# A change to a kernel

A Trainium2 kernel in raw Bass. Each change is traced through the code before it is run; then its result is given, and at the end why.

## The inputs

From the reference program:

~~~python
D_MODEL = 1024
BATCH = 1
SEQ = 256
DEPTH = 2
CHUNK = 64
N_META = 16
N_PAD = CHUNK - N_META
N_MIXERS = 2
RMS_EPS = 1e-6
L2_EPS = 1e-6
GDN_QK_HEADS = 8
GDN_V_HEADS = 16
GDN_HEAD_DIM = 128
GDN_CONV = 4
GDN_KEY_DIM = GDN_QK_HEADS * GDN_HEAD_DIM
GDN_VAL_DIM = GDN_V_HEADS * GDN_HEAD_DIM
GDN_QKV_DIM = 2 * GDN_KEY_DIM + GDN_VAL_DIM
GDN_IN = GDN_QKV_DIM + GDN_VAL_DIM + 2 * GDN_V_HEADS
ML_HEADS = 4
ML_QK_DIM = 128
ML_V_DIM = 256
ML_GATE_CAP = 15.0
ML_QK_TOT = ML_HEADS * ML_QK_DIM
ML_V_TOT = ML_HEADS * ML_V_DIM
ML_IN = 2 * ML_QK_TOT + 2 * ML_V_TOT + 2 * ML_HEADS
FFN_DIM = 2816
FFN_CONV = 3
N_GDN_LAYERS = (DEPTH + 1) // 2
N_ML_LAYERS = DEPTH // 2
MEM_LEN = 256
POOL_GROUPS = 4
POOL_WINDOWS = (2, 4, 8, 16)
POOL_WIDTH = D_MODEL // 2
POOL_GC = POOL_WIDTH // POOL_GROUPS
N_HEADS = 8
HEAD_DIM = 64
ATTN_WIDTH = N_HEADS * HEAD_DIM
IDX_HEADS = 8
IDX_DIM = 64
TOPK_MAX = 256
Q_BLOCK = 128
ATTN_SCALE = HEAD_DIM ** -0.5
MEM_HEADS = 4
MEM_HEAD_DIM = 128
def setup_inputs(seed=0):
    out = dict(first_inputs(seed))
    for name, value in second_inputs(seed + 1).items():
        if name != "x":
            out[name + "_2"] = value
    return out
def setup_inputs(seed=0):
    import zlib
    import numpy as np
    out = dict(_drawn_inputs(seed))
    spreads = {}
    factors = {'ffn_conv_b': 3.852,
     'norm_g_2': 7.088,
     'pool_scale_2': 8.0,
     'mem_norm_g_2': 8.0,
     'rel_bias_2': 2.898}
    for name, (base, spread) in spreads.items():
        noise = np.random.default_rng([zlib.crc32(name.encode()), seed]).standard_normal(out[name].shape)
        drawn = base * np.exp(spread * noise) if base else spread * noise
        out[name] = __import__('jax').numpy.asarray(drawn.astype(out[name].dtype))
    for name, factor in factors.items():
        out[name] = (out[name] * factor).astype(out[name].dtype)
    return out
~~~

## The kernel

This version passes the check below. Parts that the changes do not touch are left out, as marked.

~~~python
from contextlib import ExitStack
import numpy as np
import concourse.bass as bass
from concourse import mybir
F32 = mybir.dt.float32
F32R = mybir.dt.float32r
ALU = mybir.AluOpType
ACT = mybir.ActivationFunctionType
AX = mybir.AxisListType.X
D = 1024
KD = 8
T = 272
TT = [(0, 16), (16, 128), (144, 128)]
NF = 22
NEG = -1e30
MARK = -3e38
UNIT = 1024
SLAB = 2 * UNIT
NSLOT = 3
NSPLIT = 5
NUNIT = 412
AHEAD = 4
EPS = 1e-6
VEC = [("norm_w", 64), ("gconv", 128), ("fconv", 264), ("fb", 88), ("gnw", 1), ("mnw", 8), ("ng2", 16),
       ("mg2", 16), ("psc", 8), ("fg2", 8), ("alog", 16), ("dtb", 16), ("gb", 2), ("eps", 1), ("eps128", 1),
       ("one", 1), ("invc", 64)]
VOFF = {}
NV = 0
# ... lines 29 to 31 left out
LV = [1, 2, 4, 8, 16, 32, 64]
CST = [("ident", 128), ("U", 128), ("NM", T), ("lm", 128 * len(LV)), ("ones", 128), ("adm", 384)]
COFF = {}
NC_ = 0
# ... lines 36 to 38 left out
class Queues:
    def __init__(self, ctx, nc):
        self.names = ["pe", "act", "dve", "pool", "sp"]
        self.sem = {e: ctx.enter_context(nc.semaphore(f"s_{e}")) for e in self.names}
        self.count = {e: 0 for e in self.names}
        self.items = {e: [] for e in self.names}
        self.on_sig = []
    def put(self, e, fn, *waits, sig=True):
        need, todo = [], list(waits)
        while todo:
            w = todo.pop(0)
            if isinstance(w, tuple) and len(w) == 2 and isinstance(w[1], int):
                need.append(w)
            else:
                todo[:0] = w
        if sig:
            self.count[e] += 1
        self.items[e].append((need, fn, self.sem[e] if sig else None))
        return (self.sem[e], self.count[e])
    def now(self):
        return [(self.sem[e], self.count[e]) for e in ("pe", "act", "dve", "pool") if self.count[e]]
    def emit(self, e, eng):
        seen = {}
        for need, fn, sem in self.items[e]:
            for s, v in need:
                if seen.get(id(s), 0) < v:
                    eng.wait_ge(s, v)
                    seen[id(s)] = v
            ins = fn(eng)
            if sem is not None:
                ins.then_inc(sem, 1)
class Banks:
    def __init__(self, aps):
        self.aps, self.free, self.idle = aps, [[] for _ in aps], list(range(len(aps)))
    def get(self):
        i = self.idle.pop(0)
        return i, self.aps[i], self.free[i]
    def put(self, i, *toks):
        self.free[i] = list(toks)
        self.idle.append(i)
def build(nc, arr, dbg=None):
    plan = []
    with ExitStack() as ctx:
        q = Queues(ctx, nc)
        def sb(name, shape, dt=F32):
            return ctx.enter_context(nc.sbuf_tensor(name, shape, dt))
# ... lines 85 to 89 left out
        hsT = sb("hsT", [128, KD, T])
        aH = sb("aH", [128, KD, T], F32R)
        aL = sb("aL", [128, KD, T], F32R)
        mixT = sb("mixT", [128, KD, T])
# ... lines 94 to 98 left out
        ARENA = 22040
# ... lines 100 to 102 left out
        psum = [ctx.enter_context(nc.psum_tensor(f"ps{i}", [128, 512], F32)) for i in range(8)]
        st_banks = Banks(psum[0:1])
        fg = Banks(psum[1:3])
        bg = Banks(psum[3:8])
        s_ld = ctx.enter_context(nc.semaphore("s_ld"))
        s_x = ctx.enter_context(nc.semaphore("s_x"))
        s_out = ctx.enter_context(nc.semaphore("s_out"))
        s_rb = ctx.enter_context(nc.semaphore("s_rb"))
        s_mw = ctx.enter_context(nc.semaphore("s_mw"))
        s_ml = ctx.enter_context(nc.semaphore("s_ml"))
        s_r1 = ctx.enter_context(nc.semaphore("s_r1"))
        s_r2 = ctx.enter_context(nc.semaphore("s_r2"))
        s_mem = ctx.enter_context(nc.semaphore("s_mem"))
        s_slot = [ctx.enter_context(nc.semaphore(f"s_slot{i}")) for i in range(NSLOT)]
        s_dbg = ctx.enter_context(nc.semaphore("s_dbg"))
        ndbg = [0]
        top = [0]
        def reset(at=0):
            top[0] = at
        def al(*shape, r=False, at=None):
            n = 1
            for s in shape:
                n *= s
            o = top[0] if at is None else at
            v = (arenaR if r else arena)[:, o:o + n]
            if at is None:
                top[0] += n
            assert o + n <= ARENA, o + n
            if len(shape) == 2:
                v = v.rearrange("p (a b) -> p a b", a=shape[0])
            elif len(shape) == 3:
                v = v.rearrange("p (a b c) -> p a b c", a=shape[0], b=shape[1])
            return v
        def C(name, a=0, n=None):
            o = COFF[name] + a
            return cst[:, o:o + (n if n is not None else dict(CST)[name] - a)]
        def V(name, i, p=128, n=1):
            o = VOFF[name] + i
            return vec[0:p, o:o + n]
        ident, U, NM, ones = C("ident"), C("U"), C("NM"), C("ones")
        plan_at = {"u": -1, "col": UNIT}
        split_tok = []
        unit_end = {}
        modes = ["ad"]
        def split(u):
            s, n = u // 2, u % NSPLIT
            raw = ring[:, s % NSLOT, (u % 2) * UNIT:(u % 2 + 1) * UNIT]
            arrived = (s_slot[s % NSLOT], 16 * (s // NSLOT + 1))
            free = unit_end[u - NSPLIT] if u >= NSPLIT else []
            md = modes[u % len(modes)]
            eh, el = {"a": "act", "d": "dve"}[md[0]], {"d": "dve", "p": "pool"}[md[1]]
            th = cp(splitH[:, n, :], raw, arrived, free, e=eh)
            tl = tt(splitL[:, n, :], raw, splitH[:, n, :].bitcast(F32), ALU.subtract, th, e=el)
            split_tok.append([th, tl])
        def prefetch(u):
            while len(split_tok) < min(u + 1, NUNIT):
                split(len(split_tok))
        def take(n, key):
            if plan_at["col"] == UNIT:
                plan_at["u"] += 1
                plan_at["col"] = 0
                prefetch(plan_at["u"] + AHEAD - 1)
            u, c = plan_at["u"], plan_at["col"]
            if c >= UNIT // 2:
                prefetch(u + AHEAD)
            assert c + n <= UNIT
            plan_at["col"] += n
            plan.append((u // 2, (u % 2) * UNIT + c, n, key))
            x = u % NSPLIT
            return (splitH[:, x, c:c + n], splitL[:, x, c:c + n], split_tok[u] if c == 0 else [],
                    u if plan_at["col"] == UNIT else None)
        def mm(out, lhsT, rhs, start, stop, *w, sig=False):
            return q.put("pe", lambda e: e.matmul(out, lhsT, rhs, start=start, stop=stop), *w, sig=sig)
        def mm3(out, blk, x, start, stop, *w, sig=False, flip=False, last=True):
            h, l, tok, end = blk
            end = end if last else None
            pairs = [(h, x[0]), (h, x[1]), (l, x[0])]
            for n, (a, b) in enumerate(pairs):
                if flip:
                    a, b = b, a
                t = mm(out, a, b, start and n == 0, stop and n == 2, tok if n == 0 else [], list(w) if n == 0 else [],
                       sig=(sig or end is not None) and n == 2)
            if end is not None:
                unit_end[end] = t
            return t
        def mmf(out, lhs, rhs, start, stop, *w, sig=False):
            mm(out, lhs[0].bitcast(F32), rhs, start, False, *w)
            return mm(out, lhs[1].bitcast(F32), rhs, False, stop, sig=sig)
        def tr(out, in_, *w, sig=False):
            n = in_.shape[0]
            return q.put("pe", lambda e: e.transpose(out, in_, ident[0:n, 0:n]), *w, sig=sig)
        def act(out, in_, f, *w, bias=0.0, scale=1.0, accum=None):
            return q.put("act", lambda e: e.activation(out, in_, f, bias=bias, scale=scale, accum_out=accum), *w)
        def tt(out, a, b, op, *w, e="dve"):
            return q.put(e, lambda g: g.tensor_tensor(out, a, b, op), *w)
        def ts(out, a, s1, op0, *w, s2=None, op1=None):
            if op1 is None:
                return q.put("dve", lambda g: g.tensor_scalar(out, a, s1, None, op0), *w)
            return q.put("dve", lambda g: g.tensor_scalar(out, a, s1, s2, op0, op1), *w)
        def stt(out, a, s, b, op0, op1, *w):
            return q.put("dve", lambda g: g.scalar_tensor_tensor(out=out, in0=a, scalar=s, in1=b, op0=op0, op1=op1), *w)
        def cp(out, a, *w, e="dve"):
            if e == "act":
                return q.put("act", lambda g: g.activation(out, a, ACT.Copy), *w)
            return q.put(e, lambda g: g.tensor_copy(out, a), *w)
        def parts(hi, lo, src, *w, eh="act", el="dve"):
            th = cp(hi, src, *w, e=eh)
            return [th, tt(lo, src, hi.bitcast(F32), ALU.subtract, th, e=el)]
        def rcp(out, a, *w):
            return q.put("dve", lambda g: g.reciprocal(out, a), *w)
        def bc(ap, n):
            p, a = ap.shape
            return ap.unsqueeze(2).broadcast_to([p, a, n])
        def bcm(ap, n):
            p, a = ap.shape
            return ap.unsqueeze(1).broadcast_to([p, n, a])
        def dump(name, ap, *w):
            if dbg is None or name not in dbg:
                return
            shape = list(ap.shape)
            o = nc.dram_tensor("dbg_" + name, shape, F32, kind="ExternalOutput").ap()
            ndbg[0] += 1
            n = ndbg[0]
            q.put("pool", lambda e: e.dma_start(o, ap).then_inc(s_dbg, 16), q.now(), sig=False)
            for e in ("pe", "act", "dve", "pool"):
                q.put(e, lambda g: g.wait_ge(s_dbg, 16 * n), sig=False)
        gens = []
        def step():
            while gens:
                try:
                    next(gens[0])
                    return
                except StopIteration:
                    gens.pop(0)
        def drain():
            while gens:
                step()
        def dense(key, cols, K, rhs, n, w, evac, steps=1):
            at = [(x + 1) * K // steps - 1 for x in range(steps)]
            for m, c0 in enumerate(cols):
                i, b, free = fg.get()
                for k in range(K):
                    t = mm3(b[:, 0:n], take(128, (*key, k * 128, c0, 128)), rhs(k), k == 0, k == K - 1,
                            (w[k] if isinstance(w, dict) else w) if m == 0 else [], free if k == 0 else [], sig=k == K - 1)
                    if k == K - 1:
                        fg.put(i, *evac(m, b, t))
                    for _ in range(at.count(k)):
                        step()
        class Stats:
            def __init__(self, n, buf=None, w=()):
                self.n, self.k, self.late = n, 0, []
                self.buf, self.w = sq if buf is None else buf, list(w)
                self.i, self.b, self.free = st_banks.get()
            def square(self, ap, tok):
                k = self.k
                self.k += 1
                if k % 4 == 3:
                    t = tt(self.buf[:, k, 0:self.n], ap, ap, ALU.mult, tok, self.w, e="pool")
                else:
                    t = act(self.buf[:, k, 0:self.n], ap, ACT.Square, tok, self.w)
                self.late.append((k, t))
            def add(self, keep=0):
                while len(self.late) > keep:
                    k, t = self.late.pop(0)
                    self.t = mm(self.b[:, 0:self.n], ones, self.buf[:, k, 0:self.n], k == 0, k == KD - 1, t, self.free,
                                sig=k == KD - 1)
            def end(self):
                self.add()
                nst[0] += 1
                r = rsts[nst[0] % 2]
                t = act(ssr[:, 0:self.n], self.b[:, 0:self.n], ACT.Sqrt, self.t, rfree, bias=V("eps", 0), scale=1.0 / D)
                st_banks.put(self.i, t)
                t = rcp(r[:, 0:self.n], ssr[:, 0:self.n], t)
                rfree[:] = [t]
                return r[:, 0:self.n], t
        def norm_to(src, n, g, gi, stats, skip=0):
            r, t = stats.end()
            r = r[:, skip:skip + n]
            ta = {}
            for k in range(KD):
                t1 = stt(sq[:, k, 0:n], src[:, k, :], V(g, gi + k), r, ALU.mult, ALU.mult, t)
                ta[k] = parts(aH[:, k, 0:n], aL[:, k, 0:n], sq[:, k, 0:n], t1, el="pool" if k % 2 else "dve")
            return ta
        def both(h, l, n=T):
            return lambda k: (h[:, k, 0:n], l[:, k, 0:n])
        rhsA = both(aH, aL)
        def mix_out(key, K, rhs, w, steps=1):
            st = Stats(T)
            def evac(m, b, t):
                t = cp(mixT[:, m, :], b[:, 0:T], t)
                st.square(mixT[:, m, :], t)
                st.add(1)
                return [t]
            dense(key, [128 * m for m in range(KD)], K, rhs, T, w, evac, steps)
            return st
        def add_norm(g, gi, st):
            r, t = st.end()
            st2 = Stats(T)
            for k in range(KD):
                t1 = stt(mixT[:, k, :], mixT[:, k, :], V(g, gi + k), r, ALU.mult, ALU.mult, t)
                t1 = tt(hsT[:, k, :], hsT[:, k, :], mixT[:, k, :], ALU.add, t1)
                st2.square(hsT[:, k, :], t1)
                st2.add(1)
            return st2
        def narrow(key, c0, n, banks_, w):
            i, b, free = banks_.get()
            for k in range(KD):
                t = mm3(b[:, 0:w], take(128, (*key, "pad", k * 128, c0, n)), (aH[:, k, 0:w], aL[:, k, 0:w]), k == 0, k == KD - 1,
                        ta[k], free, sig=k == KD - 1)
            return i, b, t
        reset()
        xt = al(3, D)
        q.put("sp", lambda e: e.dma_start(xt[0:16, 0, :], arr["meta_tokens"]).then_inc(s_x, 16), sig=False)
        for c in (1, 2):
            src = arr["x"][0, (c - 1) * 128:c * 128, :]
            q.put("sp", lambda e, c=c, src=src: e.dma_start(xt[:, c, :], src).then_inc(s_x, 16), sig=False)
        q.put("sp", lambda e: e.dma_start(cst[:, :], arr["cst"]).then_inc(s_ld, 16), sig=False)
        q.put("sp", lambda e: e.dma_start(vec[:, :], arr["vec"]).then_inc(s_ld, 16), sig=False)
        LD, XL = (s_ld, 32), (s_x, 48)
        st = Stats(T)
        for k in range(KD):
            i, b, free = fg.get()
            for c, (o, P) in enumerate(TT):
                t = tr(b[:, o:o + P], xt[0:P, c, k * 128:(k + 1) * 128], LD, XL, free, sig=c == 2)
            t = cp(hsT[:, k, :], b[:, 0:T], t)
            fg.put(i, t)
            st.square(hsT[:, k, :], t)
            st.add(1)
        ta = norm_to(hsT[:, :, :], T, "norm_w", 0, st)
        reset()
        oT = al(16, T)
# ... lines 334 to 337 left out
        BETA, G_, NG, EG, NEG_EG, EKT, EGL = range(7)
        def GS(c, n, P, h=0, m=16):
            return gs[0:P, c, n * 16 + h:n * 16 + h + m]
# ... lines 341 to 348 left out
        def gates():
            i, b, t = narrow(("gdn_w_in", 0), 6144, 32, bg, T)
            t = cp(gT[0:32, :], b[0:32, 0:T], t)
            bg.put(i, t)
            te = act(nea, V("alog", 0, 128, 16), ACT.Exp)
            yield
            i, b, free = bg.get()
            for c, (o, P) in enumerate(TT):
                t2 = tr(b[0:P, c * 32:(c + 1) * 32], gT[0:32, o:o + P], t, free, sig=c == 2)
            yield
# ... lines 359 to 401 left out
        W = []
# ... lines 403 to 405 left out
        S = fsq[:, 1088:1600].rearrange("p (a b) -> p a b", a=4)
# ... lines 407 to 409 left out
        RB = [dict(zip(("vn", "vs", "oo", "rr"), first))] + \
# ... lines 411 to 417 left out
        def pump():
            while live:
                for _ in range(len(live)):
                    x = live.pop(0)
                    try:
                        idle = next(x)
                    except StopIteration:
                        break
                    live.append(x)
                    if not idle:
                        break
                yield
        def start(x):
            live.append(x)
            if not gens:
                gens.append(pump())
        def banks(n):
            while len(bg.idle) < n:
                yield True
# ... lines 437 to 450 left out
        def core(g, par, tin):
            qk = qkT[g % 3]
            Q, K = qk[:, 0:2, :], qk[:, 2:4, :]
# ... lines 454 to 718 left out
        for ph in range(5):
# ... lines 720 to 732 left out
            late = []
            def evac(m, b, t):
                for f in late:
                    f()
                late.clear()
                kind, x = tiles[m]
                if kind < 3:
                    if kind == 2:
                        while vtdone[0] < ph:
                            step()
                    dst = qkT[ph % 3][:, m, :] if m < 4 else vT[:, m - 4, :]
                    t1 = act(dst, b[:, 0:T], ACT.Copy, t, wait if m < 4 else list(vTfree), scale=V("gconv", 4 * x + 3))
                    for d in range(1, 4):
                        t1 = stt(dst[:, d:T], b[:, 0:T - d], V("gconv", 4 * x + 3 - d), dst[:, d:T], ALU.mult, ALU.add, t1)
                    tap[m] = t1
                    if m % 4 == 3:
                        full = qkT[ph % 3][:, :, :] if m == 3 else vT[:, :, :]
                        late.append(lambda: tq.append(act(full, full, ACT.Silu, [tap[n] for n in range(m - 3, m + 1)])))
                    return [t1]
                gz = x // 4
                if gz == 2:
                    while vtdone[0] < 4:
                        step()
                buf = vT if gz == 2 else szT
                tap[x] = cp(buf[:, x % 4, :], b[:, 0:T], t, list(vTfree) if gz == 2 else list(szfree), e="act" if x % 2 else "dve")
                if x % 4 == 3:
                    def gate():
                        t2 = act(buf[:, :, :], buf[:, :, :], ACT.Silu, [tap[n] for n in range(x - 3, x + 1)])
                        if gz == 3:
                            tz3.append(t2)
                            return
                        while gz not in gdone:
                            step()
                        for h, e in ((0, "dve"), (2, "pool")):
                            o_ = oT[:, 4 * gz + h:4 * gz + h + 2, :]
                            szfree.append(tt(o_, o_, buf[:, h:h + 2, :], ALU.mult, t2, gdone[gz], e=e))
                    late.append(gate)
                return [tap[x]]
            dense(("gdn_w_in", 0), [(4096 if kd == 3 else 0) + 128 * x for kd, x in tiles], KD, rhsA, T, ta, evac, steps=6)
            for f in late:
                f()
            if ph == 0:
                drain()
            if ph < 4:
                start(core(ph, par, tq))
        drain()
        top[0] = 16 * T
        oH, oL = al(16, T, r=True), al(16, T, r=True)
        tend = q.now()
        tos = {}
        for g in range(4):
            x = slice(4 * g, 4 * g + 4)
            t = parts(oH[:, x, :], oL[:, x, :], oT[:, x, :], tend, el="pool" if g == 3 else "dve")
            tos.update({k: t for k in range(4 * g, 4 * g + 4)})
        st = add_norm("norm_w", 8, mix_out(("gdn_w_out", 0), 16, both(oH, oL), tos))
        dump("hs_a", hsT[:, :, :])
        def ffn_area():
            reset()
            return al(NF, T, r=True), al(NF, T, r=True), [al(T) for _ in range(6)]
        def ffn(layer, st, fH, fL, ct):
            fence = q.now()
            ta = norm_to(hsT[:, :, :], T, "norm_w", layer * 32 + 16, st)
            cfr = [fence] * 6
            hold = {}
            tap = {}
            tact = {}
            cols = []
            for j in range(NF):
                cols += [128 * j, 128 * (NF + j)]
            def evac(m, b, t):
                x = cols[m] // 128
                s = m % 6
                wi = layer * 132 + 3 * x
                t1 = act(ct[s], b[:, 0:T], ACT.Identity, t, cfr[s], scale=V("fconv", wi + 2), bias=V("fb", layer * 44 + x))
                for d in (1, 2):
                    t1 = stt(ct[s][:, d:T], b[:, 0:T - d], V("fconv", wi + 2 - d), ct[s][:, d:T], ALU.mult, ALU.add, t1)
                tap[m] = t1
                later(m - 1)
                return [t1]
            def later(m):
                s, j = m % 6, m // 2
                if m < 0:
                    return
                if m % 2 == 0:
                    hold[m] = act(ct[s], ct[s], ACT.Silu, tap[m])
                    if m >= 2:
                        x = (m - 1) % 6
                        cfr[x] = cfr[x - 1] = tact[j - 1] = parts(fH[:, j - 1, :], fL[:, j - 1, :], ct[x], hold[m - 1], fence,
                                                                  el="pool")
                else:
                    hold[m] = tt(ct[s], ct[s - 1], ct[s], ALU.mult, tap[m], hold[m - 1], e="pool")
                    if j == NF - 1:
                        tact[j] = parts(fH[:, j, :], fL[:, j, :], ct[s], hold[m], fence, el="pool")
            dense(("ffn_w_up", layer), cols, KD, rhsA, T, ta, evac)
            later(2 * NF - 1)
            return add_norm("norm_w", layer * 32 + 24, mix_out(("ffn_w_down", layer), NF, both(fH, fL), tact))
        area = ffn_area()
        rrep = al(8, 511)
        relb = al(8)
        hot = al(511)
        scr = nc.dram_tensor("rel_scratch", [8, 128, 511], F32, kind="Internal").ap()
        def rel_bias(fence):
            q.put("pool", lambda e: e.dma_start(relb[0:32, :], arr["rel_bias_2"]).then_inc(s_rb, 16), fence, sig=False)
            q.put("pool", lambda e: e.dma_start(hot[0:32, :], arr["hot"]).then_inc(s_rb, 16), sig=False)
            for _ in range(4):
                yield
            tl = []
            for h in range(8):
                i, b, free = bg.get()
                t = mm(b[:, 0:511], relb[0:32, h:h + 1].broadcast_to([32, 128]), hot[0:32, :], True, True, (s_rb, 32), free,
                       sig=True)
                yield
                t = cp(rrep[:, h, :], b[:, 0:511], t, fence)
                bg.put(i, t)
                tl.append(t)
            q.put("pool", lambda e: e.dma_start(scr.rearrange("h p n -> p h n"), rrep).then_inc(s_r1, 16), tl, sig=False)
        gens.append(rel_bias(q.now()))
        st = ffn(0, st, *area)
        drain()
        dump("hs_b", hsT[:, :, :])
        fence = q.now() + [(s_r1, 16)]
        ta = norm_to(hsT[:, :, :], T, "norm_w", 32, st)
        reset()
        mq = al(4, T)
        mk = al(4, T)
        mv = al(8, T)
        og = al(8, T)
        vt = al(3, 4, 257)
        li = al(T)
        lf = al(T)
        bb = al(T)
        cc = al(T)
        MM = al(T)
        mrow = al(T)
        ctok = al(3, 4)
        mtok = al(3, 4)
        WD = [al(4, T - o) for o, P in TT]
        ed = [al(T), al(T)]
        hh = [al(4, 256) for _ in range(2)]
        hT = mixT
        hH, hL = al(8, T, r=True), al(8, T, r=True)
        f8 = al(3, 6, 4)
        gb15 = al(2)
        tgb = ts(gb15[0:4, :], V("gb", 0, 4, 2), 1.0 / 15, ALU.mult, fence)
        ib, b, t = narrow(("ml_w_in", 0), 3072, 4, fg, T)
        ib2, b2, t2 = narrow(("ml_w_in", 0), 3076, 4, fg, T)
        t1 = act(li[0:4, :], b[0:4, 0:T], ACT.Tanh, t, fence, tgb, scale=1.0 / 15, bias=gb15[0:4, 0:1])
        t2 = act(lf[0:4, :], b2[0:4, 0:T], ACT.Tanh, t2, fence, scale=1.0 / 15, bias=gb15[0:4, 1:2])
        fg.put(ib, t1)
        fg.put(ib2, t2)
        t2 = act(lf[0:4, :], lf[0:4, :], ACT.Exp, t2, scale=-15.0)
        t2 = act(lf[0:4, :], lf[0:4, :], ACT.Ln, t2, bias=V("one", 0, 4))
        t2 = ts(lf[0:4, :], lf[0:4, :], -1.0, ALU.mult, t2)
        tb = q.put("dve", lambda g: g.memset(cc[0:4, :], 0.0), fence)
        tb = q.put("dve", lambda g: g.tensor_tensor_scan(bb[0:4, :], lf[0:4, :], cc[0:4, :], 0.0, ALU.add, ALU.add), t2, tb)
        tc = stt(cc[0:4, :], li[0:4, :], 15.0, bb[0:4, :], ALU.mult, ALU.subtract, tb, t1)
        tM = q.put("dve", lambda g: g.tensor_tensor_scan(MM[0:4, :], cc[0:4, :], cc[0:4, :], 0.0, ALU.max, ALU.max), tc)
        tm_ = tt(mrow[0:4, :], bb[0:4, :], MM[0:4, :], ALU.add, tM)
        tones = q.put("pool", lambda g: g.memset(vt[:, :, :, 256:257], 1.0), fence)
        mtk = {}
        def ml_evac(m, b, t):
            if m < 4:
                t2 = act(mq[:, m, :], b[:, 0:T], ACT.Copy, t, fence, scale=128.0 ** -0.5)
            elif m < 8:
                t2 = cp(mk[:, m - 4, :], b[:, 0:T], t, fence)
            elif m < 16:
                t2 = cp(mv[:, m - 8, :], b[:, 0:T], t, fence, e="act" if m % 2 else "dve")
            else:
                t2 = act(og[:, m - 16, :], b[:, 0:T], ACT.Sigmoid, t, fence)
            mtk[m] = t2
            return [t2]
        thl = {}
        def ml_core():
# ... lines 906 to 950 left out
            def products(ci):
                oi, Pi = TT[ci]
                F = lambda n: f8[0:Pi, ci, n, :]
                ts_ = []
                for h in range(4):
# ... lines 956 to 963 left out
                    bg.put(i, t3)
                    ts_ += [t1, t2]
                    yield
                if ci == 0:
# ... lines 968 to 971 left out
                t = tt(F(4), F(4), F(2), ALU.mult, t)
                t = act(F(4), F(4), ACT.Sqrt, t, bias=V("eps", 0, Pi), scale=1.0 / 256)
                t = rcp(F(5), F(4), t)
                tf[ci] = tt(F(5), F(5), F(2), ALU.mult, t)
# ... lines 976 to 978 left out
            def back(ci):
                oi, Pi = TT[ci]
                tn = []
                for h in range(4):
                    x = hh[ci % 2][0:Pi, h, :]
                    f = f8[0:Pi, ci, 5, h:h + 1]
                    tn.append(act(x, x, ACT.Copy, tf[ci], scale=f) if h % 2 else ts(x, x, f, ALU.mult, tf[ci]))
                yield
                for h in range(4):
                    while 17 + 2 * h not in mtk:
                        yield
                    i, b, free = bg.get()
# ... lines 991 to 993 left out
                    for x in range(2):
                        t3 = stt(hT[:, 2 * h + x, oi:oi + Pi], b[:, x * Pi:(x + 1) * Pi], V("mnw", 2 * h + x),
                                 og[:, 2 * h + x, oi:oi + Pi], ALU.mult, ALU.mult, t, mtk[16 + 2 * h + x], fence)
                    bg.put(i, t3)
                    if ci == 2:
                        t3 = parts(hH[:, 2 * h:2 * h + 2, :], hL[:, 2 * h:2 * h + 2, :], hT[:, 2 * h:2 * h + 2, :], t3, fence)
                        thl[2 * h] = thl[2 * h + 1] = t3
                    yield
            yield from products(0)
            yield from products(1)
            yield from back(0)
            yield from products(2)
            yield from back(1)
            yield from back(2)
        cols = [128 * m for m in range(24)]
        dense(("ml_w_in", 0), cols[:8], KD, rhsA, T, ta, ml_evac)
        gens.append(ml_core())
        dense(("ml_w_in", 0), cols[8:], KD, rhsA, T, ta, lambda m, b, t: ml_evac(8 + m, b, t), steps=3)
        drain()
        st = add_norm("norm_w", 40, mix_out(("ml_w_out", 0), KD, both(hH, hL), thl))
        dump("hs_c", hsT[:, :, :])
        N = 256
        xT = hsT[:, :, 16:T]
        area = ffn_area()
        memx = al(2, D)
        memN = al(KD, N)
        mst = al(8)
        YB = ARENA - 16 * N
        assert top[0] <= YB
        mH0, mL0 = al(KD, N, r=True, at=YB), al(KD, N, r=True, at=YB + KD * N)
        mscr = nc.dram_tensor("mem_scratch", [128, KD, N], F32, kind="Internal").ap()
        tmem = {}
        def memory(fence):
            for x in range(2):
                src = arr["mem_2"][0, x * 128:(x + 1) * 128, :]
                q.put("pool", lambda e, x=x, src=src: e.dma_start(memx[:, x, :], src).then_inc(s_mem, 16), fence, sig=False)
            for _ in range(4):
                yield
            tq = []
            junk = memN.rearrange("p a b -> p (a b)")
            for x in range(2):
                t = act(junk[:, x * D:(x + 1) * D], memx[:, x, :], ACT.Square, (s_mem, 32), fence, accum=mst[:, x:x + 1])
                t = act(mst[:, 2 + x:3 + x], mst[:, x:x + 1], ACT.Sqrt, t, bias=V("eps", 0), scale=1.0 / D)
                t = rcp(mst[:, 4 + x:5 + x], mst[:, 2 + x:3 + x], t)
                tq.append(ts(memx[:, x, :], memx[:, x, :], mst[:, 4 + x:5 + x], ALU.mult, t))
                yield
            tl = []
            for k in range(KD):
                i, b, free = bg.get()
                for x in range(2):
                    t = tr(b[:, x * 128:(x + 1) * 128], memx[:, x, k * 128:(k + 1) * 128], tq, free, sig=x == 1)
                yield
                t = cp(memN[:, k, :], b[:, 0:N], t, fence)
                bg.put(i, t)
                tl.append(t)
            q.put("pool", lambda e: e.dma_start(mscr, memN).then_inc(s_mw, 16), tl, sig=False)
            for k in range(KD):
                t = ts(memN[:, k, :], memN[:, k, :], V("mg2", k), ALU.mult, (s_mw, 16))
                tmem[0, k] = parts(mH0[:, k, :], mL0[:, k, :], memN[:, k, :], t, fence)
                yield
        gens.append(memory(q.now()))
        st = ffn(1, st, *area)
        drain()
        dump("hs_d", hsT[:, :, :])
        bgs, bg2 = Banks(psum[3:6]), Banks(psum[6:8])
        bgs.free, bg2.free = bg.free[0:3], bg.free[3:5]
        assert len(bg.idle) == 5
        bg = bgs
        reset()
        bias0 = al(8, 128)
        bias1 = al(8, 256)
        mark = top[0]
        def skew(base, W_):
            a = scr[0:8, 0:128, 0:W_]
            return bass.AP(a.tensor, base, [[510, 128], [128 * 511, 8], [1, W_]])
        fence = q.now()
        q.put("pool", lambda e: e.dma_start(bias0, skew(255, 128)).then_inc(s_r2, 16), (s_r1, 16), fence, sig=False)
        q.put("pool", lambda e: e.dma_start(bias1, skew(127, 256)).then_inc(s_r2, 16), sig=False)
        tbias = (s_r2, 32)
        rhsN = both(aH, aL, N)
        for l in range(2):
            fence = q.now()
            if l == 0:
                ta = norm_to(xT, N, "ng2", 0, st, 16)
            else:
                ta = norm_to(xT, N, "ng2", 8, st)
            reset(mark)
            ikT = al(N)
            iqT = al(4, N)
            iw = al(2, 8)
            iwT = rl0 = al(N)
            acc = al(N)
            rl = [rl0, al(N)]
            bmx = [al(N), al(N)]
            mx8 = al(8)
            madd = [al(128), al(N)]
            m1 = top[0]
            aqT = al(4, N)
            akT = al(4, N)
            avt = al(2, 512)
            Lg = [al(N), al(N)]
# ... lines 1095 to 1108 left out
            mH1, mL1 = al(KD, N, r=True, at=m2), al(KD, N, r=True, at=m1)
            zz, pool_z = mixT[:, 0:4, 0:N], mixT[:, 4:8, 0:N]
            tk = {}
            def to(name, dst, f=ACT.Copy, w=()):
                def evac(m, b, t):
                    if f == ACT.Copy and m % 2 == 0:
                        tk[name, m] = cp(dst[:, m, :], b[:, 0:N], t, fence, w)
                    else:
                        tk[name, m] = act(dst[:, m, :], b[:, 0:N], f, t, fence, w)
                    return [tk[name, m]]
                return evac
            def four(name, dst, c0, f=ACT.Copy, steps=1, w=()):
                dense(("w_in_2", l), [c0 + 128 * m for m in range(4)], KD, rhsN, N, ta, to(name, dst, f, w), steps=steps)
                return [tk[name, m] for m in range(4)]
            def tokens(name, h, lo, key, c0, dst, w):
                ib = [fg.get() for _ in range(2)]
                for k in range(KD):
                    blk = take(512, (*key, k * 128, c0, 512))
                    for x in range(2):
                        sl = slice(x * 128, (x + 1) * 128)
                        t = mm3(ib[x][1][:, :], blk, (h[:, k, sl], lo[:, k, sl]), k == 0, k == KD - 1, w[k], ib[x][2],
                                sig=k == KD - 1, flip=True, last=x == 1)
                        if k == KD - 1:
                            tk[name, x] = cp(dst[:, x, :], ib[x][1][:, :], t, fence, e="act" if x else "dve")
                    if k % 2:
                        step()
                for x in range(2):
                    fg.put(ib[x][0], tk[name, x])
            tm = {k: tmem[l, k] for k in range(KD)}
            dense(("w_mem_kv_2", l), [128 * m for m in range(4)], KD, both(mH, mL, N), N, tm, to("mk", mkT))
            tokens("mv", mH, mL, ("w_mem_kv_2", l), 512, mvt, tm)
            i, b, free = fg.get()
            for k in range(KD):
                t = mm3(b[:, 0:N], take(128, ("w_in_2", l, "dup", k * 128, 3584, 64)), rhsN(k), k == 0, k == KD - 1, ta[k], free,
                        sig=k == KD - 1)
            tik = cp(ikT, b[:, 0:N], t, fence)
            fg.put(i, tik)
            i, b, t = narrow(("w_in_2", l), 3648, 8, fg, N)
            t = act(iwT[0:8, :], b[0:8, 0:N], ACT.Copy, t, fence, scale=(64.0 ** -0.5) * (8.0 ** -0.5))
            fg.put(i, t)
            tiq = four("iq", iqT, 3072)
            i, b, free = fg.get()
            for x in range(2):
                t2 = tr(b[:, x * 8:x * 8 + 8], iwT[0:8, x * 128:(x + 1) * 128], t, free, sig=x == 1)
            tiw = cp(iw[:, :, :], b[:, 0:16].rearrange("p (a b) -> p a b", a=2), t2, fence)
            fg.put(i, tiw)
            def half(ap, h):
                return ap[64 * (h % 2):64 * (h % 2) + 64]
            def index():
                prev = fence
                rfree = [fence, fence]
                for x, Wd in ((0, 128), (1, 256)):
                    a0 = C("adm", 0, 128) if x == 0 else C("adm", 128, 256)
                    ta_ = cp(acc[:, 0:Wd], a0, prev)
                    for h in range(8):
                        i, b, free = bg.get()
                        t = mm(b[:, 0:Wd], half(iqT, h)[:, h // 2, x * 128:(x + 1) * 128], half(ikT, h)[:, 0:Wd], True, True,
                               tiq, tik, free, sig=True)
                        tr_ = act(rl[h % 2][:, 0:Wd], b[:, 0:Wd], ACT.Relu, t, rfree[h % 2])
                        bg.put(i, tr_)
                        ta_ = stt(acc[:, 0:Wd], rl[h % 2][:, 0:Wd], iw[:, x, h:h + 1], acc[:, 0:Wd], ALU.mult, ALU.add, tr_,
                                  ta_, tiw)
                        rfree[h % 2] = [ta_]
                        yield
                    t = ta_
                    for r in range(8):
                        t = q.put("dve", lambda g, n=Wd: g.max(mx8, acc[:, 0:n]), t)
                        t = q.put("dve", lambda g, n=Wd: g.match_replace(acc[:, 0:n], mx8, acc[:, 0:n], MARK), t)
                        if r % 3 == 2:
                            yield
                    t = ts(madd[x], acc[:, 0:Wd], MARK, ALU.not_equal, t, s2=NEG, op1=ALU.mult)
                    tk["madd", x] = t
                    prev = [t]
            gens.append(index())
            four("aq", aqT, 1024, steps=3)
            four("ak", akT, 1536, steps=3)
            tokens("av", aH, aL, ("w_in_2", l), 2048, avt, ta)
            def softmax_pv(x, h, nb, pi, t, vtok_, vcols, tv_, bo, freeo):
                yield from banks(1)
# ... lines 1188 to 1200 left out
            def turns(*chains):
                chains = list(chains)
                while chains:
                    c = chains.pop(0)
                    try:
                        next(c)
                    except StopIteration:
                        continue
                    chains.append(c)
                    yield
# ... lines 1211 to 1344 left out
                    def evac_g(m_, b, t):
                        tk["g"] = act(gate[s2], b[:, 0:N], ACT.Sigmoid, t, gfree[s2])
                        return [tk["g"]]
                    def evac_b(m_, b, t):
                        if br == 0:
                            t2 = tt(sq[:, m, 0:N], b[:, 0:N], gate[s2], ALU.mult, t, tk["g"])
                            tmg[m] = t2
                        else:
                            t2 = tt(pbuf[s2], b[:, 0:N], gate[s2], ALU.mult, t, tk["g"], pfree[s2])
                            tmg[m] = tt(sq[:, m, 0:N], sq[:, m, 0:N], pbuf[s2], ALU.add, t2, tmg[m], e="pool")
                            pfree[s2] = [tmg[m]]
                            if br == 2:
                                tmg[m] = parts(gH[:, m, :], gL[:, m, :], sq[:, m, 0:N], tmg[m], tbr)
                        gfree[s2] = [t2]
                        return [t2]
# ... lines 1360 to 1365 left out
            if l == 0:
                q.put("pool", lambda e: e.dma_start(sq[:, :, 0:N], mscr).then_inc(s_ml, 16), list(tmg.values()), sig=False)
                def regain(tall=tall, mH1=mH1, mL1=mL1):
                    for _ in range(4):
                        yield
                    for k in range(KD):
                        t = ts(sq[:, k, 0:N], sq[:, k, 0:N], V("mg2", 8 + k), ALU.mult, (s_ml, 16), tall)
                        tmem[1, k] = parts(mH1[:, k, :], mL1[:, k, :], sq[:, k, 0:N], t, tall)
                        if k % 2:
                            yield
                gens.append(regain())
            def evac_x(m, b, t):
                t2 = tt(xT[:, m, :], b[:, 0:N], xT[:, m, :], ALU.add, t)
                st.square(xT[:, m, :], t2)
                st.add(1)
                return [t2]
# ... lines 1382 to 1389 left out
        for x in range(2):
# ... lines 1391 to 1397 left out
            dst = arr["out"][0, x * 128:(x + 1) * 128, :]
            q.put("act", lambda e, x=x, dst=dst: e.dma_start(dst, fin[:, x, :]).then_inc(s_out, 16), q.now(), sig=False)
        q.put("act", lambda e: e.wait_ge(s_out, 32), sig=False)
        if ndbg[0]:
            q.put("pool", lambda e: e.wait_ge(s_dbg, 16 * ndbg[0]), sig=False)
        assert plan_at["u"] + 1 == NUNIT and plan_at["col"] == UNIT, (plan_at["u"] + 1, plan_at["col"])
        nslab = (NUNIT + 1) // 2
        wst = nc.dram_tensor("wst", [nslab, 128, SLAB], F32, kind="ExternalInput").ap()
        block = ctx.enter_context(nc.Block())
        @block.gpsimd
        def _(eng):
            q.emit("pool", eng)
        @block.scalar
        def _(eng):
            q.emit("act", eng)
        @block.vector
        def _(eng):
            q.emit("dve", eng)
        @block.tensor
        def _(eng):
            q.emit("pe", eng)
        @block.sync
        def _(eng):
            q.emit("sp", eng)
            seen = {}
            for s in range(nslab):
                if s >= NSLOT:
                    for u in (2 * (s - NSLOT), 2 * (s - NSLOT) + 1):
                        sem, v = split_tok[u][1]
                        if seen.get(id(sem), 0) < v:
                            eng.wait_ge(sem, v)
                            seen[id(sem)] = v
                eng.dma_start(ring[:, s % NSLOT, :], wst[s]).then_inc(s_slot[s % NSLOT], 16)
# ... lines 1431 to 1435 left out
    def put(name, a, off=0):
        c[:a.shape[0], COFF[name] + off:COFF[name] + off + a.shape[1]] = a
# ... lines 1438 to 1448 left out
def buckets():
    rel = np.arange(511) - 255
    n = np.abs(rel)
    large = 8 + (np.log(np.maximum(n, 1) / 8.0) / np.log(128.0) * 8).astype(np.int64)
    large = np.minimum(large, 15)
    bucket = np.where(rel > 0, 16, 0) + np.where(n < 8, n, large)
    return ((np.arange(32)[:, None] == bucket[None, :]) * 1.0).astype(np.float32)
def vectors(a):
    v = np.zeros((128, NV), np.float32)
    def put(name, x):
        v[:x.shape[0], VOFF[name]:VOFF[name] + x.shape[1]] = x
    def feat(x):
        return np.asarray(x).reshape(-1, 128).T
# ... lines 1462 to 1484 left out
    for s, c, cols, key in plan:
# ... lines 1486 to 1495 left out
def kernel(**inputs):
    import concourse.bacc as _bacc
    from concourse.bass_utils import run_bass_kernel_spmd as _run
    return launch(inputs, None, _bacc, _run)
def launch(inputs, dbg, _bacc, _run):
    a = {k: np.asarray(v) for k, v in inputs.items()}
    nc = _bacc.Bacc("TRN2", target_bir_lowering=False, num_devices=1)
    arrays = {"cst": constants(), "vec": vectors(a), "hot": buckets()}
    for n in ("x", "meta_tokens", "mem_2", "rel_bias_2"):
        arrays[n] = np.ascontiguousarray(a[n])
    arr = {n: nc.dram_tensor(n, list(v.shape), F32, kind="ExternalInput").ap() for n, v in arrays.items()}
    arr["out"] = nc.dram_tensor("out", [1, 256, D], F32, kind="ExternalOutput").ap()
    plan, n = build(nc, arr, dbg)
    arrays["wst"] = pack(a, plan, n)
    r = _run(nc, [arrays], core_ids=[0])
    return r.results[0]["out"]
~~~

## The check

Each version is built for the chip and then run in the instruction-level simulator with its race detector on. The run must end, and the outputs must be finite and agree with the reference within bounds. A version can fail by a data race, a semaphore race, a deadlock, NaN or inf, wrong values, a read of memory that it has not written, or a refusal by the build. The simulator fills memory that was never written with NaN and refuses most reads of bytes that still belong to an earlier tile.

## Change 1, to the kernel above

~~~diff
--- before.py
+++ after.py
@@ -241,6 +241,18 @@
             at = [(x + 1) * K // steps - 1 for x in range(steps)]
             for m, c0 in enumerate(cols):
                 i, b, free = fg.get()
+                if m == 0 and K == KD and isinstance(w, dict) and plan_at["col"] == UNIT:
+                    blks = [take(128, (*key, k * 128, c0, 128)) for k in range(K)]
+                    for k, (h, lo, tok, end) in enumerate(blks):
+                        mm(b[:, 0:n], h, rhs(k)[0], k == 0, False, tok, w[k][0], free if k == 0 else [])
+                        mm(b[:, 0:n], lo, rhs(k)[0], False, False)
+                    for k, (h, lo, tok, end) in enumerate(blks):
+                        t = mm(b[:, 0:n], h, rhs(k)[1], False, k == K - 1, w[k], sig=k == K - 1)
+                    unit_end[end] = t
+                    fg.put(i, *evac(m, b, t))
+                    for _ in range(steps):
+                        step()
+                    continue
                 for k in range(K):
                     t = mm3(b[:, 0:n], take(128, (*key, k * 128, c0, 128)), rhs(k), k == 0, k == K - 1,
                             (w[k] if isinstance(w, dict) else w) if m == 0 else [], free if k == 0 else [], sig=k == K - 1)
@@ -253,14 +265,20 @@
                 self.n, self.k, self.late = n, 0, []
                 self.buf, self.w = sq if buf is None else buf, list(w)
                 self.i, self.b, self.free = st_banks.get()
-            def square(self, ap, tok):
+            def square(self, ap, tok, psum=False):
                 k = self.k
                 self.k += 1
-                if k % 4 == 3:
+                if k % 4 == 3 and not psum:
                     t = tt(self.buf[:, k, 0:self.n], ap, ap, ALU.mult, tok, self.w, e="pool")
                 else:
                     t = act(self.buf[:, k, 0:self.n], ap, ACT.Square, tok, self.w)
                 self.late.append((k, t))
+                return t
+            def pair(self, ap, tok):
+                k = self.k
+                self.k += 2
+                t = act(self.buf[:, k:k + 2, 0:self.n], ap, ACT.Square, tok, self.w)
+                self.late += [(k, t), (k + 1, t)]
             def add(self, keep=0):
                 while len(self.late) > keep:
                     k, t = self.late.pop(0)
@@ -275,9 +293,8 @@
                 t = rcp(r[:, 0:self.n], ssr[:, 0:self.n], t)
                 rfree[:] = [t]
                 return r[:, 0:self.n], t
-        def norm_to(src, n, g, gi, stats, skip=0):
+        def norm_to(src, n, g, gi, stats):
             r, t = stats.end()
-            r = r[:, skip:skip + n]
             ta = {}
             for k in range(KD):
                 t1 = stt(sq[:, k, 0:n], src[:, k, :], V(g, gi + k), r, ALU.mult, ALU.mult, t)
@@ -286,24 +303,54 @@
         def both(h, l, n=T):
             return lambda k: (h[:, k, 0:n], l[:, k, 0:n])
         rhsA = both(aH, aL)
-        def mix_out(key, K, rhs, w, steps=1):
+        def mix_out(key, K, rhs, w, g, gi, steps=1):
             st = Stats(T)
             def evac(m, b, t):
-                t = cp(mixT[:, m, :], b[:, 0:T], t)
-                st.square(mixT[:, m, :], t)
+                t1 = act(mixT[:, m, :], b[:, 0:T], ACT.Copy, t, scale=V(g, gi + m))
+                t2 = st.square(b[:, 0:T], t, psum=True)
                 st.add(1)
-                return [t]
+                return [t1, t2]
             dense(key, [128 * m for m in range(KD)], K, rhs, T, w, evac, steps)
             return st
-        def add_norm(g, gi, st):
+        def add_norm(st, g, gi, adds=True):
             r, t = st.end()
             st2 = Stats(T)
-            for k in range(KD):
-                t1 = stt(mixT[:, k, :], mixT[:, k, :], V(g, gi + k), r, ALU.mult, ALU.mult, t)
-                t1 = tt(hsT[:, k, :], hsT[:, k, :], mixT[:, k, :], ALU.add, t1)
-                st2.square(hsT[:, k, :], t1)
-                st2.add(1)
+            st2.scaled = {}
+            r2 = bcm(r, 2)
+            pair = lambda x, j: x[:, 2 * j:2 * j + 2, :]
+            t1 = {}
+            for j in (0, 3, 1, 2):
+                t1[j] = tt(pair(mixT, j), pair(mixT, j), r2, ALU.mult, t, e="pool" if j == 3 else "dve")
+                if j == 3:
+                    t1[j] = tt(pair(hsT, j), pair(hsT, j), pair(mixT, j), ALU.add, t1[j], e="pool")
+                elif j:
+                    t1[j - 1] = tt(pair(hsT, j - 1), pair(hsT, j - 1), pair(mixT, j - 1), ALU.add, t1[j - 1])
+            t1[2] = tt(pair(hsT, 2), pair(hsT, 2), pair(mixT, 2), ALU.add, t1[2])
+            for j in range(4):
+                st2.pair(pair(hsT, j), t1[j])
+                for k in (2 * j, 2 * j + 1):
+                    st2.scaled[k] = act(mixT[:, k, :], hsT[:, k, :], ACT.Copy, t1[j], scale=V(g, gi + k))
+                if adds:
+                    st2.add(2)
             return st2
+        def norm_scaled(n, st, skip=0):
+            r, t = st.end()
+            r2 = bcm(r[:, skip:skip + n], 2)
+            ta, t1 = {}, {}
+            src = lambda j: mixT[:, 2 * j:2 * j + 2, skip:skip + n]
+            dst = lambda x, j: x[:, 2 * j:2 * j + 2, 0:n]
+            def lo(j, e):
+                t2 = tt(dst(aL, j), src(j), dst(aH, j).bitcast(F32), ALU.subtract, th[j], e=e)
+                for k in (2 * j, 2 * j + 1):
+                    ta[k] = [th[j], t2]
+            th = {}
+            for j in range(4):
+                t1[j] = tt(src(j), src(j), r2, ALU.mult, t, st.scaled[2 * j], st.scaled[2 * j + 1])
+                th[j] = cp(dst(aH, j), src(j), t1[j], e="act")
+                if j >= 1:
+                    lo(j - 1, "pool" if j == 2 else "dve")
+            lo(3, "pool")
+            return ta
         def narrow(key, c0, n, banks_, w):
             i, b, free = banks_.get()
             for k in range(KD):
@@ -784,14 +831,14 @@
             x = slice(4 * g, 4 * g + 4)
             t = parts(oH[:, x, :], oL[:, x, :], oT[:, x, :], tend, el="pool" if g == 3 else "dve")
             tos.update({k: t for k in range(4 * g, 4 * g + 4)})
-        st = add_norm("norm_w", 8, mix_out(("gdn_w_out", 0), 16, both(oH, oL), tos))
+        st = add_norm(mix_out(("gdn_w_out", 0), 16, both(oH, oL), tos, "norm_w", 8), "norm_w", 16)
         dump("hs_a", hsT[:, :, :])
         def ffn_area():
             reset()
             return al(NF, T, r=True), al(NF, T, r=True), [al(T) for _ in range(6)]
-        def ffn(layer, st, fH, fL, ct):
+        def ffn(layer, st, fH, fL, ct, *then):
             fence = q.now()
-            ta = norm_to(hsT[:, :, :], T, "norm_w", layer * 32 + 16, st)
+            ta = norm_scaled(T, st)
             cfr = [fence] * 6
             hold = {}
             tap = {}
@@ -825,7 +872,7 @@
                         tact[j] = parts(fH[:, j, :], fL[:, j, :], ct[s], hold[m], fence, el="pool")
             dense(("ffn_w_up", layer), cols, KD, rhsA, T, ta, evac)
             later(2 * NF - 1)
-            return add_norm("norm_w", layer * 32 + 24, mix_out(("ffn_w_down", layer), NF, both(fH, fL), tact))
+            return add_norm(mix_out(("ffn_w_down", layer), NF, both(fH, fL), tact, "norm_w", layer * 32 + 24), *then)
         area = ffn_area()
         rrep = al(8, 511)
         relb = al(8)
@@ -847,11 +894,11 @@
                 tl.append(t)
             q.put("pool", lambda e: e.dma_start(scr.rearrange("h p n -> p h n"), rrep).then_inc(s_r1, 16), tl, sig=False)
         gens.append(rel_bias(q.now()))
-        st = ffn(0, st, *area)
+        st = ffn(0, st, *area, "norm_w", 32)
         drain()
         dump("hs_b", hsT[:, :, :])
         fence = q.now() + [(s_r1, 16)]
-        ta = norm_to(hsT[:, :, :], T, "norm_w", 32, st)
+        ta = norm_scaled(T, st)
         reset()
         mq = al(4, T)
         mk = al(4, T)
@@ -1010,7 +1057,7 @@
         gens.append(ml_core())
         dense(("ml_w_in", 0), cols[8:], KD, rhsA, T, ta, lambda m, b, t: ml_evac(8 + m, b, t), steps=3)
         drain()
-        st = add_norm("norm_w", 40, mix_out(("ml_w_out", 0), KD, both(hH, hL), thl))
+        st = add_norm(mix_out(("ml_w_out", 0), KD, both(hH, hL), thl, "norm_w", 40), "norm_w", 48)
         dump("hs_c", hsT[:, :, :])
         N = 256
         xT = hsT[:, :, 16:T]
@@ -1052,7 +1099,7 @@
                 tmem[0, k] = parts(mH0[:, k, :], mL0[:, k, :], memN[:, k, :], t, fence)
                 yield
         gens.append(memory(q.now()))
-        st = ffn(1, st, *area)
+        st = ffn(1, st, *area, "ng2", 0, False)
         drain()
         dump("hs_d", hsT[:, :, :])
         bgs, bg2 = Banks(psum[3:6]), Banks(psum[6:8])
@@ -1073,10 +1120,6 @@
         rhsN = both(aH, aL, N)
         for l in range(2):
             fence = q.now()
-            if l == 0:
-                ta = norm_to(xT, N, "ng2", 0, st, 16)
-            else:
-                ta = norm_to(xT, N, "ng2", 8, st)
             reset(mark)
             ikT = al(N)
             iqT = al(4, N)
@@ -1136,6 +1179,7 @@
                     fg.put(ib[x][0], tk[name, x])
             tm = {k: tmem[l, k] for k in range(KD)}
             dense(("w_mem_kv_2", l), [128 * m for m in range(4)], KD, both(mH, mL, N), N, tm, to("mk", mkT))
+            ta = norm_scaled(N, st, 16) if l == 0 else norm_to(xT, N, "ng2", 8, st)
             tokens("mv", mH, mL, ("w_mem_kv_2", l), 512, mvt, tm)
             i, b, free = fg.get()
             for k in range(KD):
~~~

### Trace

1. Hunks in order.
 - `dense`: new first-column branch when `K == KD`, `w` is a dict and `plan_at["col"] == UNIT`. Touches an fg bank, one split unit and `unit_end`.
 - `Stats.square` gains `psum`; `Stats.pair` squares two columns of `sq`.
 - `norm_to` loses `skip`.
 - `mix_out` takes `g, gi`: two ACT reads of the bank, writing `mixT` and `sq`.
 - `add_norm` works in pairs on DVE and Pool, leaves `hsT * g` in `mixT`, and may defer its ones-matmuls.
 - `norm_scaled` is new: `mixT` times r, then `aH`, `aL`.
 - The GDN, FFN and ML call sites change arguments.
 - In the `l` loop the norm moves behind the `mk` dense.

2. `dense` branch, takes. Eight takes of 128 make 1024 = `UNIT`, so exactly one unit u is consumed. The first take calls `prefetch(u+3)`; from c = 512 it calls `prefetch(u+4)`. Splitting u+4 needs `unit_end[u+4-5] = unit_end[u-1]`. Is that key set although no matmul of u is queued yet? The branch requires `col == UNIT`, so unit u-1 was wholly taken. The matmul of its last block was put before this call, and `if end is not None: unit_end[end] = t` ran. For k=7 `end` is u, and the leftover loop variable carries it into `unit_end[end] = t`, where t is the signalled last matmul. No KeyError arises.

3. Does the unit count still reach 412? `narrow` takes 128 wide eight times, `tokens` 512 eight times, and no column is added or dropped. `plan` records whatever order results, and `pack` uses `plan`. The count holds.

4. Waits in the branch. The k=0 matmul has `tok` (both halves of the split) and `free`; the first loop waits `w[k][0]` and reads only `rhs(k)[0]`; the second waits the whole `w[k]` before reading the low part. Is `w[k][0]` always a token? `norm_to` and `tmem` store `parts(...)`, a list `[th, tl]`; `norm_scaled` stores `[th[j], t2]`; `thl` stores `t3 = parts(...)`; `tmg` ends as `parts` for br == 2. A bare tuple would give a semaphore there, but no printed K=8 dict holds one. `start` is set on the first of 24 matmuls only, `stop` on the last, and the bank belongs to this group alone. The accumulation is sound.

5. Steps: the old code stepped after chosen k; now `evac` comes first, then `steps` calls. `evac` for m=0 in GDN needs `wait`, built before the dense, and for kind 2 or gz 2 it loops on `step()` itself. Every wait names a token already put, so no cycle is created on the in-order queues. The split and slab chain is unchanged: slab s waits for splits of slab s-3.

6. `mix_out` evac: `t1 = act(mixT[:, m, :], b..., ACT.Copy, t, scale=V(g, gi + m))`, then Square from the same bank. Both are on ACT, so no two engines meet on the bank, and `[t1, t2]` both return to `fg.put`. With `psum=True` the Pool path is skipped, which matters because GpSimd cannot read PSUM, as the Trainium skill's PSUM page states. The square is of the unscaled value, as the statistics need. A per-partition scale with Copy is a form already used for `gconv`.

7. Old contents of `sq` and `mixT` at that moment. `sq`'s last readers are ones-matmuls earlier on PE; the TensorE page has matmuls complete in program order, and the Square waits a later one. Before a down projection `mixT`'s last readers are `norm_scaled`'s ACT copies and its DVE and Pool subtractions; PE waited every `ta[k]` at the following dense. For ML, `hT` is `mixT`; its `fence` precedes `norm_scaled`, so the fence alone does not cover those reads. However `stt(hT...)` also waits `mtk[16 + ...]`, an evacuation of matmuls behind `narrow`, which waited all `ta[k]`. Ordered.

8. `add_norm`. Does the multiply wait for the `mixT` copies? It waits `t`: reciprocal, behind Sqrt on ACT, behind the last ones-matmul, behind the Square of m=7, which follows all copies in ACT's strict FIFO. Trips: j=0 multiplies pair 0 on DVE; j=3 multiplies and adds on Pool, the add with its multiply's token; j=1 multiplies pair 1 and adds pair 0; j=2 multiplies pair 2 and adds pair 1; then pair 2 is added. So every `t1[j]` names an add. `st2.pair` and the scaled write into `mixT` wait that add, which was the last reader of `mixT`. `sq` is free because `t` follows the last ones-matmul on it. Shapes are [128, 2, 272] throughout, with r broadcast on the middle axis by `bcm`. All SBUF operands start at partition 0.

9. r buffers: two alternate. Pool reads buffer a in `add_norm`; the next `end()` uses b, and the one after writes a. The intervening Sqrt waits ones-matmuls on pair 3, which wait Pool's add. The WAR is closed.

10. `norm_scaled`: t1 waits r and both `scaled` tokens; `aH` comes from ACT, and `lo` waits `th[j]`. Calls are lo(0), lo(1), lo(2), lo(3), so all eight `ta` entries exist. `aH`'s old readers on PE precede the ones-matmuls that r depends on. Gains: 8 then 16, 24 then 32, 40 then 48, 56 then `ng2` 0, matching the removed lines.

11. Deferred case, `adds=False`, l=0. The single stats bank stays held until `norm_scaled` after the `mk` dense; no printed line calls `Stats` between. `sq` and `mixT` must survive: that dense writes `mkT`, and `zz` and `pool_z` are views only. The bias DMAs write the arena under a fence, and the pending matmuls read `sq`. `skip=16` takes columns 16..271 of both `mixT` and r and writes 0..255. The name `ta` is rebound before `narrow`, `four` and `tokens("av")` use it.

12. l=1: `norm_to` also moves. Its `sq` writes follow `regain`'s reads, since they wait the reciprocal: the DVE reads are ahead of it in DVE order, and ACT reads precede the Sqrt it waits. A suspicion: `evac_x` keeps one square late (`st.add(1)`), so the k=7 ones-matmul now follows the `mk` dense. Could `mkT` overwrite that square's buffer? The `Stats` buffer there and the place of `mkT` are in left-out lines; nothing printed shows an overlap, so this stays an unproved risk.

13. Weighing: no printed line fails. The riskiest new access is `scaled` kept in `mixT` while later phases reuse it, closed by `mtk[16 + 2 * h + x]` behind matmuls that waited `ta`. The remaining doubt is the unseen buffer of step 12, which would be a race. The forecast is a pass.

Verdict before the run: it passes the check (chance of passing: 83 in 100).

### Result

The version passed the check.

## Why change 1 passed

A near version failed with a data race:

~~~text
PsumBankConflict: PSUM bank conflict (core 0): Activation READ(ps1) and the earlier DVE READ(ps1) both use PSUM bank 1, partitions 0-31, and nothing orders them: the earlier instruction is DVE instruction #646 and engine Activation is only synchronized with DVE instructions through #643.
[cut]
~~~

From that version to this one:

~~~diff
--- before.py
+++ after.py
@@ -307,5 +307,5 @@
             st = Stats(T)
             def evac(m, b, t):
-                t1 = ts(mixT[:, m, :], b[:, 0:T], V(g, gi + m), ALU.mult, t)
+                t1 = act(mixT[:, m, :], b[:, 0:T], ACT.Copy, t, scale=V(g, gi + m))
                 t2 = st.square(b[:, 0:T], t, psum=True)
                 st.add(1)
~~~

The change gives each output bank of `mix_out` two readers where there was one. The place that could most easily have broken is its `evac`. The scaled copy and `st.square(b[:, 0:T], t, psum=True)` both read bank `b`, and both wait only for `t`, the last matmul.

They are safe because the copy is `act(mixT[:, m, :], b[:, 0:T], ACT.Copy, t, scale=V(g, gi + m))` and, with `psum=True`, the square is always an `act` too. Both reads sit on the ScalarE queue, which the Trainium skill's PSUM page calls strict FIFO. `return [t1, t2]` makes the bank's next matmul wait for both.

The near version made the copy with `ts`, on VectorE. Nothing then ordered the two reads, and the message reports an Activation read and a DVE read of `ps1` in bank 1, ordered only up to #643 while the DVE read is #646. It names no source lines, but the fix moves only that copy to ACT and the result passes, so these two reads are the pair. The old kernel had one bank reader: `cp` on VectorE, with the square reading `mixT`.

The deciding rule is in the message and in that page, which counts two reads as a collision: two engines may not use one bank and quadrant unordered. The near version was not run on a chip; by that page it does harm there wherever the two reads overlap in time.

The trace in hindsight. The forecast was right. Step 6 decided it: it saw two reads of one bank and closed them with both being on ACT, and it saw that `psum=True` skips the Pool path. Step 13 ranks `scaled` in `mixT` as riskiest instead, a judgement of rank. One detail of step 7 is false: before the GDN `mix_out` the ones-matmuls are not the last readers of `sq`, because `norm_to` then writes `sq` and its `parts` read it on ACT, DVE and Pool. The order holds all the same, since that `mix_out`'s matmuls wait `tos`, which waits `tend = q.now()`. The recounts agree: 24 matmuls in the new `dense` branch, eight takes of 128 per unit, columns 16..271, gains 8 to 56. Step 12 left open whether `mkT` overlaps the late square's buffer in left-out lines; the pass settles that for the simulator only. Step 5 rested on the unprinted setting of `wait`, and step 4 on an unprinted caller for `tmg`.

To carry over. When a change adds a second reader to a PSUM bank and quadrant, check that both reads are on one engine's queue or that one is ordered after the other, since two unordered reads on ScalarE and VectorE collide there too. Check also that the bank's release carries both tokens, or the later read's where the two are on one engine's queue or the later waits for the earlier.
